# Folding the pool matrix into the u-slab weights with float16-pair products, and the reordered schedule of the first token tile

A Trainium2 kernel in Tile, reviewed for correctness before it was run.

## The reference

~~~python
import math
import jax, jax.numpy as jnp
from jax import lax
import numpy as np
D_MODEL = 1024
BATCH = 1
SEQ = 4096
DEPTH = 1
D_MIX = D_MODEL
D_ATTN = D_MIX // 2
D_POOL = D_MIX - D_ATTN
HEAD_DIM = 64
N_Q_HEADS = D_ATTN // HEAD_DIM
N_KV_HEADS = 2
Q_PER_KV = N_Q_HEADS // N_KV_HEADS
D_KV = N_KV_HEADS * HEAD_DIM
WINDOW = 128
BLOCK = 128
N_BUCKETS = 32
MAX_DISTANCE = 128
POOL_WINDOWS = (2, 4, 8, 16)
N_POOL_GROUPS = len(POOL_WINDOWS)
POOL_GROUP = D_POOL // N_POOL_GROUPS
D_IN = 2 * D_ATTN + 2 * D_KV + 2 * D_POOL
EPS = 1e-6
NEG = -1e30
kernel_name = "hymba_bidir_swa_pool_hybrid"
def rmsnorm(x, g):
    xf = x.astype(jnp.float32)
    y = xf * lax.rsqrt(jnp.mean(xf * xf, axis=-1, keepdims=True) + EPS)
    return (y * g.astype(jnp.float32)).astype(x.dtype)
def t5_bucket(rel):
    nb = N_BUCKETS // 2
    max_exact = nb // 2
    ret = jnp.where(rel > 0, nb, 0)
    n = jnp.abs(rel)
    nf = jnp.maximum(n, 1).astype(jnp.float32)
    large = max_exact + (jnp.log(nf / max_exact) / math.log(MAX_DISTANCE / max_exact)
                         * (nb - max_exact)).astype(jnp.int32)
    large = jnp.minimum(large, nb - 1)
    return ret + jnp.where(n < max_exact, n, large)
def banded_attention(q, k, v, rel_bias, sink):
    B, S = q.shape[0], q.shape[1]
    nb = S // BLOCK
    qb = q.reshape(B, nb, BLOCK, N_KV_HEADS, Q_PER_KV, HEAD_DIM)
    pad = ((0, 0), (BLOCK, BLOCK), (0, 0), (0, 0))
    kp = jnp.pad(k, pad).reshape(B, nb + 2, BLOCK, N_KV_HEADS, HEAD_DIM)
    vp = jnp.pad(v, pad).reshape(B, nb + 2, BLOCK, N_KV_HEADS, HEAD_DIM)
    kw = jnp.concatenate([kp[:, :-2], kp[:, 1:-1], kp[:, 2:]], axis=2)
    vw = jnp.concatenate([vp[:, :-2], vp[:, 1:-1], vp[:, 2:]], axis=2)
    scale = HEAD_DIM ** -0.5
    s = jnp.einsum('bnqkgd,bnskd->bnkgqs', qb, kw).astype(jnp.float32) * scale
    qi = jnp.arange(BLOCK)[:, None]
    kj = jnp.arange(3 * BLOCK)[None, :]
    rel = (kj - BLOCK) - qi
    bias = rel_bias.astype(jnp.float32)[t5_bucket(rel)]
    bias = jnp.transpose(bias, (2, 0, 1)).reshape(N_KV_HEADS, Q_PER_KV, BLOCK, 3 * BLOCK)
    key_pos = jnp.arange(nb)[:, None] * BLOCK - BLOCK + jnp.arange(3 * BLOCK)[None, :]
    valid = (jnp.abs(rel) <= WINDOW)[None] & ((key_pos >= 0) & (key_pos < S))[:, None, :]
    s = jnp.where(valid[None, :, None, None], s + bias[None, None], NEG)
    sk = sink.astype(jnp.float32).reshape(1, 1, N_KV_HEADS, Q_PER_KV, 1, 1)
    m = jnp.maximum(jnp.max(s, axis=-1, keepdims=True), sk)
    p = jnp.exp(s - m)
    p = p / (jnp.sum(p, axis=-1, keepdims=True) + jnp.exp(sk - m))
    o = jnp.einsum('bnkgqs,bnskd->bnqkgd', p.astype(v.dtype), vw)
    return o.reshape(B, S, N_Q_HEADS * HEAD_DIM)
def multiscale_pool(u, pool_w, pool_scale):
    B, S, _ = u.shape
    uf = u.astype(jnp.float32)
    c = jnp.concatenate([jnp.zeros((B, 1, D_POOL), jnp.float32), jnp.cumsum(uf, axis=1)], axis=1)
    t = jnp.arange(S)
    outs = []
    for gi, w in enumerate(POOL_WINDOWS):
        left = w // 2
        right = w - 1 - left
        lo = jnp.maximum(t - left, 0)
        hi = jnp.minimum(t + right + 1, S)
        sl = slice(gi * POOL_GROUP, (gi + 1) * POOL_GROUP)
        cg = c[..., sl]
        mean = (cg[:, hi] - cg[:, lo]) / (hi - lo).astype(jnp.float32)[None, :, None]
        outs.append(mean - uf[..., sl])
    y = jnp.stack(outs, axis=2)
    y = jnp.einsum('bsgc,gcd->bsgd', y, pool_w.astype(jnp.float32)).reshape(B, S, D_POOL)
    return (y * pool_scale.astype(jnp.float32)).astype(u.dtype)
def setup_inputs(seed: int = 0) -> dict:
    key = jax.random.key(seed)
    ks = jax.random.split(key, 10)
    f32 = jnp.float32
    x = jax.random.normal(ks[0], (BATCH, SEQ, D_MODEL), f32)
    pre_norm_g = 1.0 + 0.05 * jax.random.normal(ks[1], (DEPTH, D_MODEL), f32)
    w_in = jax.random.normal(ks[2], (DEPTH, D_MODEL, D_IN), f32) * D_MODEL ** -0.5
    rel_bias = 0.5 * jax.random.normal(ks[3], (N_BUCKETS, N_Q_HEADS), f32)
    attn_sink = 0.5 * jax.random.normal(ks[4], (DEPTH, N_Q_HEADS), f32)
    pool_w = jax.random.normal(ks[5], (DEPTH, N_POOL_GROUPS, POOL_GROUP, POOL_GROUP), f32) * POOL_GROUP ** -0.5
    pool_scale = 1.0 + 0.1 * jax.random.normal(ks[6], (DEPTH, D_POOL), f32)
    w_out = jax.random.normal(ks[7], (DEPTH, D_MIX, D_MODEL), f32) * D_MIX ** -0.5
    post_norm_g = 1.0 + 0.05 * jax.random.normal(ks[8], (DEPTH, D_MODEL), f32)
    return {"x": x, "pre_norm_g": pre_norm_g, "w_in": w_in, "rel_bias": rel_bias,
            "attn_sink": attn_sink, "pool_w": pool_w, "pool_scale": pool_scale,
            "w_out": w_out, "post_norm_g": post_norm_g}
def reference(x, pre_norm_g, w_in, rel_bias, attn_sink, pool_w, pool_scale, w_out, post_norm_g):
    B, S, _ = x.shape
    splits = [D_ATTN, D_ATTN + D_KV, D_ATTN + 2 * D_KV,
              2 * D_ATTN + 2 * D_KV, 2 * D_ATTN + 2 * D_KV + D_POOL]
    for l in range(DEPTH):
        h = rmsnorm(x, pre_norm_g[l])
        proj = jnp.einsum('bsd,de->bse', h, w_in[l])
        q, k, v, g_a, u_p, g_p = jnp.split(proj, splits, axis=-1)
        q = q.reshape(B, S, N_Q_HEADS, HEAD_DIM)
        k = k.reshape(B, S, N_KV_HEADS, HEAD_DIM)
        v = v.reshape(B, S, N_KV_HEADS, HEAD_DIM)
        a = banded_attention(q, k, v, rel_bias, attn_sink[l]) * jax.nn.silu(g_a)
        p = multiscale_pool(u_p, pool_w[l], pool_scale[l]) * jax.nn.silu(g_p)
        mixed = jnp.einsum('bse,ed->bsd', jnp.concatenate([a, p], axis=-1), w_out[l])
        x = x + rmsnorm(mixed, post_norm_g[l])
    return x
_drawn_inputs = setup_inputs
def setup_inputs(seed=0):
    import zlib
    import numpy as np
    out = dict(_drawn_inputs(seed))
    spreads = {}
    factors = {'attn_sink': 8.0}
    for name, (base, spread) in spreads.items():
        noise = np.random.default_rng([zlib.crc32(name.encode()), seed]).standard_normal(out[name].shape)
        drawn = base * np.exp(spread * noise) if base else spread * noise
        out[name] = __import__('jax').numpy.asarray(drawn.astype(out[name].dtype))
    for name, factor in factors.items():
        out[name] = (out[name] * factor).astype(out[name].dtype)
    return out
~~~

## The kernel before

This version passed the check below.

Parts that the change does not touch are left out, as marked.

~~~python
from contextlib import ExitStack
import numpy as np
import concourse.bass as bass
import concourse.tile as tile
from concourse import mybir
from concourse._compat import with_exitstack
F32 = mybir.dt.float32
F16 = mybir.dt.float16
BF16 = mybir.dt.bfloat16
I32 = mybir.dt.int32
AF = mybir.ActivationFunctionType
ALU = mybir.AluOpType
PSUM = bass.MemoryType.PSUM
DRAM = bass.MemoryType.DRAM
P = 128
S = 4096
D = 1024
KT = D // P
T = 512
NM = S // T
NB = S // P
BPM = T // P
NH = 8
PT_BUFS = 3
QH = 64
PN_BUFS = 2
QR = 32
NK = 2 * P + QR
NC = 3 * P + 1
BW = 3 * P + 2
W_BUFS = 6
EPS = 1e-6
NEG = -1e30
NF = 4 * P
FR = 32
A_GP, A_GA, A_U = 0, 4, 8
B_K, B_V, B_Q = 0, 1, 2
SB = 12
O11, O12, O21, O22, OT1, OT2, OT4, OT3 = range(8)
HK = KT // 2
UT = 2 * P
NU = S // UT
H_SCALE = 2.0**9
HALF = 2 * P
X_SQ = 1.0 / (D**0.5 * H_SCALE)
W_SCALE = 2.0**14
QKV_EVAC = 2.0**-13
UP_EVAC = 2.0**-35
GA_SCALE = 2.0**-35
P_SCALE = 2.0**14
@with_exitstack
def hybrid_layer(ctx: ExitStack, tc, io, out):
    nc = tc.nc
    ctx.enter_context(nc.allow_low_precision("float16 pairs that carry a float32"))
    const = ctx.enter_context(tc.tile_pool(name="const", bufs=1))
    comm = ctx.enter_context(tc.tile_pool(name="comm", bufs=2))
    dram = ctx.enter_context(tc.tile_pool(name="dram", bufs=1, space=DRAM))
    gemm = ctx.enter_context(tc.tile_pool(name="gemm", bufs=1, space=PSUM))
    banks = [0]
    def bank(name):
        banks[0] += 1
        return gemm.tile([P, T], F32, name=name, tag=f"acc{banks[0] % 3}")
    g_pre = const.tile([P, KT], F32, name="g_pre")
    nc.sync.dma_start(g_pre, io["g_pre"])
    mhalf = const.tile([P, 1], F32, name="mhalf")
    nc.vector.memset(mhalf, -0.5)
    raw = const.tile([P, W_BUFS, D], F32, name="raw")
    yflat = const.tile([P, NH * BW + D], F32, name="ybig")
    ybig = yflat[:, : 4 * D].rearrange("p (s d) -> p s d", s=4)
    xt = const.tile([P, 3, 2, 2, HK, HALF], F16, name="xt")
    raw16 = raw.rearrange("p s d -> p (s d)").bitcast(F16)
    wa = const.tile([P, 3, 2, 7 * HK, HALF], F16, name="wa")
    wa_rows = wa.rearrange("p q a (s k) c -> p (q a) s (k c)", s=7)
# ... lines 74 to 76 left out
    wq_a = raw16[:, 7 * D : 11 * D].rearrange("p (s a j k c) -> p s a j k c", s=2, a=2, j=2, k=HK)
    kk = [raw.rearrange("p s d -> p (s d)")[:, 22 * UT + UT * i : 23 * UT + UT * i] for i in range(2)]
    bias = yflat[:, : NH * BW].rearrange("p (h k) -> p h k", h=NH)
    gpost = yflat[:, NH * BW :]
    sc = const.tile([P, 18], F32, name="sc")
    isc = const.tile([P, 18], F32, name="isc")
    cg = const.tile([P, 8], F32, name="cg")
    usc = const.tile([P, 4], F32, name="usc")
    cga = const.tile([P, 2], F32, name="cga")
    invc = const.tile([P, NH], F32, name="invc")
    negc = const.tile([P, NH], F32, name="negc")
    nsink = const.tile([P, NH], F32, name="nsink")
    rowsc = const.tile([P, KT], F32, name="rowsc")
    sigma = const.tile([P, 1], F32, name="sigma")
    epss = const.tile([P, 1], F32, name="epss")
    psc = const.tile([P, 4], F32, name="psc")
# ... lines 93 to 106 left out
    FIRST = {
# ... lines 108 to 110 left out
    f_row = dram.tile([NH, 512], F32, name="f_row")
    f_scr = dram.tile([NH, FR + 1, NF], F32, name="f_scr")
    x_scr = dram.tile([NU, P, 2, 2, HK, HALF], F16, name="x_scr")
    rs_scr = dram.tile([NM, T], F32, name="rs_scr")
    yp_scr = dram.tile([NB, P, 4, P], F32, name="yp_scr")
    ga_scr = dram.tile([NB, P, 4, P], F32, name="ga_scr")
    w_scr = dram.tile([8, P, 2, HK, 512], F16, name="w_scr")
    kv_scr = dram.tile([8, P, 2, 512], F16, name="kv_scr")
    wq_scr = dram.tile([8, P, 2, 2, 512], F16, name="wq_scr")
    y_scr = dram.tile([NM, 2, P, 2, 2, HK, HALF], F16, name="y_scr")
    def load_wo(o):
        nc.sync.dma_start(wo[o], w_scr[o].rearrange("p w (h k) c -> p w h k c", h=2))
    def scale_pow(dst, n2, floor, top, op=ALU.add):
        m2 = comm.tile([P, 1], F32, name="m2", tag="m2")
        nc.vector.tensor_reduce(out=m2, in_=n2, axis=mybir.AxisListType.X, op=op)
        m3 = comm.tile([P, 1], F32, name="m3", tag="m3")
        nc.vector.tensor_scalar(
            out=m3, in0=m2, scalar1=floor, scalar2=2.0 / (top * top), op0=ALU.max, op1=ALU.mult
        )
        m4 = comm.tile([P, 1], F32, name="m4", tag="m4")
        nc.vector.tensor_scalar(
            out=m4.bitcast(I32), in0=m3.bitcast(I32), scalar1=24, scalar2=127,
            op0=ALU.logical_shift_right, op1=ALU.bitwise_xor,
        )
        nc.vector.tensor_scalar(
            out=m4.bitcast(I32), in0=m4.bitcast(I32), scalar1=23, scalar2=None,
            op0=ALU.logical_shift_left,
        )
        n = dst.shape[1]
        nc.vector.tensor_scalar(
            out=dst, in0=m4 if n == 1 else m4.to_broadcast([P, n]), scalar1=2.0**63, scalar2=None,
            op0=ALU.mult,
        )
    with ExitStack() as actx:
        pa = actx.enter_context(tc.tile_pool(name="pa", bufs=2))
        pa1 = actx.enter_context(tc.tile_pool(name="pa1", bufs=1))
        psa = actx.enter_context(tc.tile_pool(name="psa", bufs=2, space=PSUM))
        ones16 = pa1.tile([P, P], BF16, name="ones16")
        nc.vector.memset(ones16, 1.0)
        ones32 = pa1.tile([P, P], F32, name="ones32")
        nc.vector.memset(ones32, 1.0)
        cbig = pa1.tile([P, 8, T], F32, name="cbig")
        edge = pa1.tile([P, 4, 16], F32, name="edge")
        pw = pa1.tile([P, 4, P], F32, name="pw")
        wsq = pa1.tile([P, 18], F32, name="wsq")
        osq = pa1.tile([P, KT], F32, name="osq")
        raw_free, c_free = list(range(W_BUFS)), list(range(8))
        def c_get():
            return c_free.pop(0)
        E = mybir.EngineType
        now = [0.0]
        plan = []
        def due(t, fn, *args):
            plan.append((t, len(plan), fn, args))
        x_p, rs_t = {}, {}
        def first_use():
            nc.scalar.activation(pa1.tile([P, 1], F32, name="dummya"), mhalf, AF.Silu)
        def x_load(b):
            nc.sync.dma_start(ybig[:, b], io["x"][b * P : (b + 1) * P, :])
        def x_square(b, eng=None, src=None):
            junk = pa.tile([P, D], BF16, name=f"jk{b}", tag="sq")
            m, i = divmod(b, BPM)
            if i == 0:
                rs_t[m] = pa.tile([P, 2, BPM], F32, name=f"ssq{m}", tag="ssq")
            acc = rs_t[m][:, 0, i : i + 1]
            src = ybig[:, b] if src is None else src
            if eng is None:
                nc.scalar.activation(junk, src, AF.Square, scale=X_SQ, accum_out=acc)
            else:
                eng.tensor_tensor_reduce(
                    out=junk, in0=src, in1=src, scale=X_SQ**2, scalar=0.0,
                    op0=ALU.mult, op1=ALU.add, accum_out=acc,
                )
        def x_scale(m, i, n=1):
# ... lines 185 to 188 left out
            nc.gpsimd.tensor_tensor(
                out=r, in0=s, in1=mhalf if n == 1 else mhalf.to_broadcast([P, n]), op=ALU.pow
            )
        def x_pair(b):
            return (
                cbig[:, 2 * b : 2 * b + 2].rearrange("p a d -> p (a d)").bitcast(F16)
                .rearrange("p (s a d) -> p s a d", s=2, a=2)
            )
        def x_high(b):
            nc.scalar.activation(
                x_pair(b)[:, :, 0], ybig[:, b].rearrange("p (s d) -> p s d", s=2), AF.Copy,
                scale=rs_t[0][:, 1, b : b + 1],
            )
        def x_low(b):
            p = x_pair(b)
            nc.vector.scalar_tensor_tensor(
                out=p[:, :, 1], in0=ybig[:, b].rearrange("p (s d) -> p s d", s=2),
                scalar=rs_t[0][:, 1, b : b + 1], in1=p[:, :, 0], op0=ALU.mult, op1=ALU.subtract,
            )
        def x_turn(b):
            h, i = divmod(b, 2)
            nc.sync.dma_start(
                xt[:, h].rearrange("p s a k t -> p (s a k) t")[:, :, i * P : (i + 1) * P],
                x_pair(b).rearrange("p s a d -> p (s a d)"), transpose=True,
            )
        XB, WB, YB = (2, 1, 0), (0, 2, 1), (1, 0, 2)
# ... lines 215 to 220 left out
        PLACE = {
# ... lines 222 to 224 left out
        def x_nat(b):
            xn_t[b] = pa.tile([P, D], F32, name=f"xn{b}", tag="xn")
            nc.sync.dma_start(xn_t[b], io["x"][b * P : (b + 1) * P, :])
        def x_nat_square(b):
            x_square(b, None, xn_t.pop(b))
        def rs_row(m):
            nc.sync.dma_start(rs_scr[m].rearrange("(b p) -> p b", p=P), rs_t[m][:, 1])
        def rs_spread(m):
            rb_t[m] = pa1.tile([P, T], F32, name=f"rb{m}", tag="rb")
            nc.sync.dma_start(
                rb_t[m], rs_scr[m].rearrange("(o t) -> o t", o=1).to_broadcast([P, T])
            )
        def y_view(i):
            return ybig[:, i].rearrange("p (k t) -> p k t", k=HK)
        def y_load(m, i):
            h, s = divmod(i, 2)
            t0 = m * T + h * HALF
            nc.sync.dma_start(
                y_view(i),
                io["xT"][s * 512 : s * 512 + 512, t0 : t0 + HALF].rearrange(
                    "(k p) t -> p k t", p=P
                ),
            )
        def y_scale(m, i, eng=nc.vector):
            h = i // 2
            r = rb_t[m][:, h * HALF : (h + 1) * HALF].rearrange("p (o t) -> p o t", o=1)
            eng.tensor_tensor(
                out=y_view(i), in0=y_view(i), in1=r.to_broadcast([P, HK, HALF]), op=ALU.mult
            )
        def x_hi(m, name):
            c, w, i = PLACE[name]
            nc.scalar.copy(couple(m, c)[:, w, 0], y_view(i))
        def x_lo(m, name, eng=nc.vector):
            c, w, i = PLACE[name]
            o = couple(m, c)
            eng.tensor_tensor(out=o[:, w, 1], in0=y_view(i), in1=o[:, w, 0], op=ALU.subtract)
        def x_sum(name, eng=nc.vector):
            o, a, b, op = {
                "S1": (Y22, Y21, Y22, ALU.add), "S3": (Y21, Y11, Y21, ALU.subtract),
                "S2": (Y11, Y22, Y11, ALU.subtract), "S4": (Y12, Y12, Y11, ALU.subtract),
            }[name]
            eng.tensor_tensor(out=ybig[:, o], in0=ybig[:, a], in1=ybig[:, b], op=op)
        def x_store(m, h):
            if m and h:
# ... lines 269 to 273 left out
        def cast(m, name, t):
            due(t, x_hi, m, name)
            due(t + 1.2, x_lo, m, name)
        w_t, n2_t, sq_t = {}, {}, {}
        gg = pa.tile([P, KT, P], BF16, name="gg", tag="yt")
        gb = g_pre.rearrange("p (k o) -> p k o", o=1).to_broadcast([P, KT, P])
        def raw_get(key):
            w_t[key] = raw_free.pop(0)
            return raw[:, w_t[key]]
        def raw_of(key):
            if w_t[key] >= W_BUFS:
                i = 2 * (w_t[key] - W_BUFS)
                return cbig[:, i : i + 2].rearrange("p a d -> p (a d)")
            return raw[:, w_t[key]]
        def raw_k(key):
            return raw_of(key).rearrange("p (k c) -> p k c", k=KT)
        raw_wait = []
        def raw_put(key, ready=False):
            if w_t[key] >= W_BUFS:
                i = 2 * (w_t.pop(key) - W_BUFS)
                c_free.extend((i, i + 1))
                return
            raw_free.insert(0 if ready else len(raw_free), w_t.pop(key))
            if raw_wait:
                raw_load(*raw_wait.pop(0))
        def raw_load(key, src):
            if raw_free:
                nc.sync.dma_start(raw_get(key), src)
            else:
                raw_wait.append((key, src))
        def w_load(si, src):
            raw_load(si, src.rearrange("p k c -> p (k c)"))
        def w_load_c(si, i):
            w_t[si] = W_BUFS + i
            nc.sync.dma_start(raw_of(si), io["w_a"][si].rearrange("p k c -> p (k c)"))
        def gain_square():
            nc.vector.tensor_tensor(out=gg, in0=gb, in1=gb, op=ALU.mult)
        def w_fold(si):
            nc.vector.tensor_tensor(out=raw_k(si), in0=raw_k(si), in1=gb, op=ALU.mult)
        def w_fold_act(si, part):
            for k in range(4 * part, 4 * part + 4):
                nc.scalar.activation(
                    raw_k(si)[:, k], raw_k(si)[:, k], AF.Copy, scale=g_pre[:, k : k + 1]
                )
        def u_load(j):
            raw_load(("u", j), io["w_uT"][j])
        def u_prod(j, half):
            wt = raw_of(("u", j))
            pp = psa.tile([P, 4, P], F32, name=f"wup{j}_{half}", tag="wup", bufs=3)
            w_t["up", j, half] = pp
            for k in range(4):
                kk = half * 4 + k
                nc.tensor.matmul(
                    pp[:, k, :], wt[:, kk * P : (kk + 1) * P], pw[:, j], start=True, stop=True
                )
        def u_fold(j, half):
            if half == 0:
                w_t[A_U + j] = w_t.pop(("u", j))
            ks = slice(half * 4, half * 4 + 4)
            nc.vector.tensor_tensor(
                out=raw_k(A_U + j)[:, ks, :], in0=w_t.pop(("up", j, half)), in1=gb[:, ks, :],
                op=ALU.mult,
            )
        def w_square_raw(si):
            t = pa.tile([P, 2, T], F32, name=f"sq{si}", tag="gp", bufs=3)
            sq_t[si] = t.rearrange("p c t -> p (c t)").bitcast(BF16)[:, :D].rearrange(
                "p (k c) -> p k c", k=KT
            )
            nc.scalar.activation(sq_t[si], raw_k(si), AF.Square)
        def w_norm_raw(si, of):
            first = of not in n2_t
            if first:
                n2_t[of] = psa.tile([P, 2, P], F32, name=f"n2_{of}", tag="n2")
            sq = sq_t.pop(si)
            for k in range(KT):
                nc.tensor.matmul(
                    n2_t[of][:, 0 if first else 1], gg[:, k, :], sq[:, k, :],
                    start=(k == 0 and first), stop=(k == KT - 1), skip_group_check=True,
                )
        def w_square(si):
            junk = pa.tile([P, D], BF16, name=f"wj{si}", tag="sq")
            nc.scalar.activation(junk, raw_of(si), AF.Square, accum_out=wsq[:, si : si + 1])
        def norm_prod(name, rhs):
            n2_t[name] = psa.tile([P, KT], F32, name=f"n2_{name}", tag="n2")[:, : rhs.shape[1]]
            nc.tensor.matmul(n2_t[name], ones32, rhs, start=True, stop=True)
        def w_norm(si):
            norm_prod(si, wsq[:, si : si + 1])
        def pair_norm(s1):
            norm_prod(s1, wsq[:, s1 : s1 + 3 : 2])
        def w_scale(si):
            scale_pow(sc[:, si : si + 1], n2_t.pop(si), 1e-20, W_SCALE)
        def pair_scale(s1):
            n2 = n2_t.pop(s1)
            if len(n2.shape) == 3:
                scale_pow(
                    sc[:, s1 : s1 + 3 : 2], n2.rearrange("p a c -> p (a c)"), 1e-20, W_SCALE,
                    ALU.max,
                )
            else:
                scale_pow(sc[:, s1 : s1 + 3 : 2], n2, 1e-20, W_SCALE)
        def w_scaled(si):
            nc.vector.reciprocal(isc[:, si : si + 1], sc[:, si : si + 1])
        def pair_scaled(s1):
            nc.vector.reciprocal(isc[:, s1 : s1 + 3 : 2], sc[:, s1 : s1 + 3 : 2])
        def pair_gate(s1):
            nc.vector.tensor_scalar(
# ... lines 380 to 387 left out
        def gate_scale():
            nc.vector.tensor_reduce(
                out=cga[:, 0:1], in_=sc[:, A_GA : A_GA + 4], axis=mybir.AxisListType.X, op=ALU.min
            )
            nc.vector.reciprocal(cga[:, 1:2], cga[:, 0:1])
            nc.vector.tensor_scalar(
                out=cga[:, 0:1], in0=cga[:, 0:1], scalar1=GA_SCALE, scalar2=None, op0=ALU.mult
# ... lines 395 to 399 left out
        def w_high(si):
            nc.scalar.activation(w_place(si, 0), raw_k(si), AF.Copy, scale=sc[:, si : si + 1])
        def w_low(si):
            nc.vector.scalar_tensor_tensor(
                out=w_place(si, 1), in0=raw_k(si), scalar=sc[:, si : si + 1], in1=w_place(si, 0),
                op0=ALU.mult, op1=ALU.subtract,
            )
        tt_t = {}
        def t_sums(s1, eng=nc.vector):
            r1, r2 = raw_of(s1), raw_of(s1 + 2)
            b11, b21, b12, b22 = r1[:, :512], r1[:, 512:], r2[:, :512], r2[:, 512:]
            tt = tt_t[s1] = c_get(), c_get()
            t1, t2 = cbig[:, tt[0]], cbig[:, tt[1]]
            def minus(o, a, b):
                eng.tensor_tensor(out=o, in0=a, in1=b, op=ALU.subtract)
            minus(t1, b12, b11)
            minus(t2, b22, t1)
# ... lines 417 to 423 left out
        def t_src(s1, i):
            o = raw_of(s1)[:, 512 * i : 512 * i + 512] if i < 2 else cbig[:, tt_t[s1][i - 2]]
            return o.rearrange("p (k c) -> p k c", k=HK)
        def t_high(s1, i):
            nc.scalar.activation(
                t_place(s1, i, 0), t_src(s1, i), AF.Copy, scale=sc[:, s1 : s1 + 1]
            )
        def t_low(s1, i):
            nc.vector.scalar_tensor_tensor(
                out=t_place(s1, i, 1), in0=t_src(s1, i), scalar=sc[:, s1 : s1 + 1],
                in1=t_place(s1, i, 0), op0=ALU.mult, op1=ALU.subtract,
            )
            if i == 1:
# ... lines 437 to 455 left out
        KV = "kv"
# ... lines 457 to 489 left out
        def row_load():
            row_t["b"] = pa1.tile([32, NH], F32, name="rbias")
            nc.sync.dma_start(row_t["b"], io["rel_bias"])
            row_t["o"] = pa.tile([32, 512], F32, name="onehot", tag="yt")
            nc.sync.dma_start(row_t["o"], io["onehot"])
        def row_prod():
            row_t["p"] = psa.tile([NH, 512], F32, name="fp", tag="wup", bufs=3)
            nc.tensor.matmul(row_t["p"], row_t["b"], row_t["o"], start=True, stop=True)
        def row_keep():
            row_t["s"] = pa.tile([NH, 512], F32, name="fs", tag="yt")
# ... lines 500 to 507 left out
        def small_loads():
            row_t["sk"] = pa1.tile([P, NH], F32, name="sk")
# ... lines 510 to 513 left out
            row_t["m"] = pa1.tile([P, 3 * P], F32, name="mask")
# ... lines 515 to 579 left out
        def out_square(k):
            junk = pa.tile([P, D], BF16, name=f"oj{k}", tag="sq")
# ... lines 582 to 597 left out
        wo_t, wt_t = {}, {}
        def wo_load(kk):
            raw_load(("w", kk), io["w_out"][kk])
        def wo_scale(kk):
            w = raw_of(("w", kk))
            nc.scalar.activation(w, w, AF.Copy, scale=rowsc[:, kk : kk + 1])
# ... lines 604 to 645 left out
        def u_tile(m, n):
            if (m, n) not in u_t:
                u_t[m, n] = pa.tile([P, 2, T + 16], F32, name=f"u{m}_{n}", tag="u", bufs=3)
            return u_t[m, n]
        def g_tile(m, n):
            if (m, n) not in g_t:
                g_t[m, n] = pa.tile([P, 2, T], F32, name=f"gp{m}_{n}", tag="gp", bufs=3)
            return g_t[m, n]
        def ga_tile(*key):
            if key not in s_t:
                s_t[key] = pa.tile(
# ... lines 657 to 687 left out
        def pool_tile(m, j):
# ... lines 689 to 692 left out
            for lv in range(j + 1):
                n -= 1 << lv
                nxt = pa.tile([P, T + 16], F32, name=f"ws{m}_{j}_{lv}", tag="ws")
# ... lines 696 to 710 left out
            if m == NM - 1 and j > 1:
                t = pa.tile([P, D], F32, name=f"yt{m}_{j}", tag="xn")[:, :T]
            else:
                t = pa.tile([P, T], F32, name=f"yt{m}_{j}", tag="yt")
# ... lines 715 to 740 left out
        def warm_up():
            junk = psa.tile([P, 512], F32, name="warm", tag="wup", bufs=3)
# ... lines 743 to 789 left out
        QU, QP, QG = 2, 0, 1
        STEPS = (
# ... lines 792 to 795 left out
        def product(m, op, q):
            name, slot, what = STEPS[op]
            if what == "p1":
                acc_t[m, q, "a"] = gemm.tile([P, 2, HALF], F32, name=f"ch{m}_{q}", tag=f"acc{q}")
            elif what == "c11":
                acc_t[m, q, "b"] = psa.tile(
                    [P, 2, HALF], F32, name=f"pb{m}_{q}", tag="wup", bufs=3
                )
            elif what == "c22":
                acc_t[m, q, "a"] = gemm.tile([P, 2, HALF], F32, name=f"cl{m}_{q}", tag=f"acc{q}")
# ... lines 806 to 852 left out
        def plain_ga(m, n, h):
            ga_bank[n, h] = acc = (
                psa.tile([P, 2, HALF], F32, name=f"pg{n}{h}", tag="wup", bufs=3) if n
                else gemm.tile([P, 2, HALF], F32, name=f"pg{n}{h}", tag=f"acc{QG}")
            )
            i = 0
            for w in range(2):
                x = couple(m, "XW"[h])[:, w]
                for k in range(HK):
                    for wi, xi in ((0, 0), (1, 0), (0, 1)):
                        for c in range(2):
                            nc.tensor.matmul(
                                acc[:, c],
                                wa[:, QG, wi, (2 * n + w) * HK + k, c * P : (c + 1) * P],
                                x[:, xi, k, :], start=(i == 0), stop=(i > 3 * 2 * KT - 3),
                                skip_group_check=True,
                            )
                            i += 1
        def plain_gates(m, n, h):
            silus(m, QG, n, h, ga_bank[n, h])
        def ga_store(m, n, h):
            s = s_t.pop((m, n, h))
            b0 = m * BPM + 2 * h
            for b in range(2):
# ... lines 877 to 909 left out
        SLOT = 5.2
        PT = 2.62
        OP = 3 * PT
        MACRO = 7 * OP
        for t, b in ((0.0, 0), (0.1, 1), (0.3, 2), (0.4, 3)):
            due(t, x_load, b)
        for t, si in ((0.2, 0), (0.25, 2), (9.5, 1), (10.8, 3)):
            due(t, w_load, si, io["w_a"][si])
        due(20.7, lambda: nc.sync.dma_start(pw, io["pool_w"].rearrange("j p c -> p j c")))
        due(20.8, u_load, 0)
        due(20.9, u_load, 2)
        for b, (s, c, h, l) in enumerate(
            ((4.7, 5.95, 7.05, 8.15), (5.95, 7.1, 8.15, 9.4), (11.4, 12.5, 15.0, 16.4),
             (12.5, 13.6, 17.3, 18.0))
# ... lines 924 to 933 left out
        ):
            due(s, w_square_raw, si)
            due(n, w_norm_raw, si, 0)
            due(f, w_fold, si)
            due(h, w_high, si)
            due(l, w_low, si)
# ... lines 940 to 957 left out
        due(21.5, c_free_all)
        def pair_split(s1, t):
            due(t, pair_norm, s1)
            due(t + 0.4, pair_scale, s1)
            due(t + 1.1, pair_scaled, s1)
            for i, si in enumerate((s1, s1 + 2)):
                due(t + 1.4 + 1.2 * i, w_high, si)
                due(t + 2.6 + 1.3 * i, w_low, si)
            if s1 < A_U:
                due(t + 5.3, pair_gate, s1)
        def t_first(s1, t):
            due(t, t_sums, s1)
            for i in (0, 1):
                due(t + 2.8 + 0.7 * i, t_high, s1, i)
                due(t + 3.5 + 0.7 * i, t_low, s1, i)
        def t_last(s1, t):
            for i in (3, 2):
                due(t + 0.7 * (3 - i), t_high, s1, i)
                due(t + 0.7 + 0.7 * (3 - i), t_low, s1, i)
        def both(j, t, d=1.9):
            for i in range(2):
                for half in range(2):
                    due(t + d * i, u_prod, j + 2 * i, half)
                    due(t + 1.1 + 0.9 * half + d * i, u_fold, j + 2 * i, half)
        def tile0(si, t):
            due(t, mm, si)
            after0(si, t + SLOT)
            return t + SLOT
        due(20.9, w_fold, 1)
        due(22.2, w_square, 1)
        due(22.2, w_fold, 3)
        due(23.5, w_square, 3)
        pair_split(1, 25.0)
        for half in range(2):
            due(27.1, u_prod, 0, half)
            due(30.5 + 0.7 * half, u_fold, 0, half)
        t = tile0(1, 29.3)
        t_first(0, 31.9)
        due(32.0, w_square, 8)
        for half in range(2):
            due(t, u_prod, 2, half)
            due(t + 1.9 + 0.7 * half, u_fold, 2, half)
        due(34.7, u_load, 1)
        due(36.4, u_load, 3)
        due(38.0, w_square, 10)
        t = tile0(3, t + 1.9)
        t_last(0, 38.0)
        due(37.9, w_fold, 4)
        due(t + 1.3, w_square, 4)
        due(t + 4.4, w_fold, 6)
        due(t + 5.7, w_square, 6)
        pair_split(8, t)
        both(1, t + 0.4)
        due(t + 4.2, w_square, 9)
        due(t + 6.1, w_square, 11)
        t = tile0(8, t + 4.2)
        t_first(1, t - 1.5)
        due(28.0, w_load_c, 4, 2)
        due(29.0, w_load_c, 6, 3)
        pair_split(9, t - 0.1)
        t = tile0(10, t)
        t_last(1, t + 1.5)
        t = tile0(9, t)
        t_first(8, t - 1.5)
        due(t + 2.5, w_fold, 5)
        due(t + 3.8, w_square, 5)
        due(t - 1.0, w_load, 5, io["w_a"][5])
        due(t + 3.0, w_load, 7, io["w_a"][7])
        pair_split(4, t - 0.1)
        t = tile0(11, t)
        t_last(8, t + 4.0)
        due(t + 0.5, w_fold, 7)
        due(t + 1.8, w_square, 7)
        t = tile0(4, t)
        pair_split(5, t - 0.1)
        t = tile0(6, t)
        t_first(9, t + 5.5)
        t_last(9, t + 10.0)
        t = tile0(5, t)
        t1 = t = tile0(7, t)
        due(t1 - 45.0, edge_load)
        due(t1 - 10.0, x_store, 0, 0)
        due(t1 - 9.0, x_store, 0, 1)
        def x_loads(m, *ts):
            for i, (a, b) in enumerate(ts):
                due(a, x_nat, m * BPM + i)
                due(b, x_nat_square, m * BPM + i)
            due(ts[-1][1] + 1.3, x_scale, m, 0, BPM)
            due(ts[-1][1] + 3.3, rs_row, m)
        x_loads(1, (27.0, 33.0), (28.0, 35.0), (36.0, 42.0), (37.0, 44.0))
        due(t1 - 16.0, rs_spread, 1)
# ... lines 1049 to 1056 left out
        due(t1 + 6.0, x_store, 1, 1)
        for i, name in enumerate(("S1", "S3", "S2", "S4")):
            due(t1 + 4.0 + 1.25 * i, x_sum, name)
        cast(1, "S2", t1 + 9.0)
# ... lines 1061 to 1063 left out
        for i, n, h in ((0, 0, 0), (1, 1, 0), (2, 0, 1), (3, 1, 1)):
            due(t1 + 5.24 * i, plain_ga, 1, n, h)
            due(t1 + 5.24 * i + 5.4, plain_gates, 1, n, h)
            due(t1 + 5.24 * i + 6.9, ga_store, 1, n, h)
        t_first(4, t1 + 14.3)
        t_last(4, t1 + 18.5)
        t_first(5, t1 + 19.5)
        t_last(5, t1 + 24.0)
        def macro_x(m, t, op, s21, s4, s3, ys):
            cast(m, "S4", s4)
# ... lines 1074 to 1090 left out
            due(op(6) + 6.0, x_store, m + 1, 1)
            for i, name in enumerate(("S1", "S3", "S2", "S4")):
                due(T0[m + 1] - (0.8 if m == 1 else 2.86) + 1.25 * i, x_sum, name)
        def x_ahead(m, t, spread=50.0):
# ... lines 1095 to 1100 left out
        def kv_level():
            k, v = SB + B_K, SB + B_V
            lev = n2_t["lev"] = comm.tile([P, 1], F32, name="lev", tag="lev")
# ... lines 1104 to 1106 left out
        def kv_even():
            w = raw_of(SB + B_V)
            nc.scalar.activation(w, w, AF.Copy, scale=n2_t.pop("lev"))
        def kv_pair():
            k, v = SB + B_K, SB + B_V
            at_(1, 15.0, w_load, v, io["w_b"][B_V])
            at_(1, 27.0, w_fold_act, v, 0)
            at_(1, 29.6, w_fold_act, v, 1)
            at_(5, 2.0, w_load, k, io["w_b"][B_K])
            at_(5, 29.0, w_load, v, io["w_b"][B_V])
            for t, si, part in ((9.5, k, 0), (12.1, k, 1), (35.6, v, 0), (38.2, v, 1)):
                at_(5, t, w_fold_act, si, part)
            for si, m, t, n in ((v, 1, 37.9, 39.5), (k, 5, 20.0, 23.4)):
                at_(m, t, w_square, si)
                at_(m, n, w_norm, si)
                at_(m, n + 0.5, w_scale, si)
# ... lines 1123 to 1126 left out
            at_(6, 2.0, q_sums, KV)
            for g, (mm, h) in enumerate(((5, 43.3), (5, 49.3), (6, 5.4), (6, 8.0))):
                at_(mm, h, q_high, KV, g)
                at_(mm, h + 1.2, q_low, KV, g)
                at_(mm, h + 3.2, q_store, KV, g)
        def wo_rows(k, m, scale, s1, s2, *highs):
            at_(m, -10.0, wo_load, k)
            at_(m, -9.9, wo_load, HK + k)
            at_(m, scale, wo_scale, k)
            at_(m, scale + 1.1, wo_scale, HK + k)
            at_(m, s1, wo_sum1, k)
            for o, h in zip((O11, O21, OT1, OT4), highs):
# ... lines 1139 to 1144 left out
        def q_pair(c, m, d, sums, *parts):
            s1, s2 = Q1 + c, Q1 + c + 2
            at_(m, d - 9.0, w_load, s1, io["w_b"][B_Q + c])
            at_(m, d - 8.9, w_load, s2, io["w_b"][B_Q + c + 2])
            for t, si, part in ((3.4, s1, 0), (6.0, s1, 1), (8.6, s2, 0), (11.2, s2, 1)):
                at_(m, d + t, w_fold_act, si, part)
            at_(m, d + 15.0, w_square, s1)
            at_(m, d + 17.0, w_square, s2)
            at_(m, d + 23.0, pair_norm, s1)
            at_(m, d + 23.5, pair_scale, s1)
# ... lines 1155 to 1223 left out
    pb = ctx.enter_context(tc.tile_pool(name="pb", bufs=2, reuse_waits="tile"))
    pb1 = ctx.enter_context(tc.tile_pool(name="pb1", bufs=1, reuse_waits="tile"))
    ps_s = ctx.enter_context(tc.tile_pool(name="ps_s", bufs=1, space=PSUM, reuse_waits="tile"))
    ps_o = ctx.enter_context(tc.tile_pool(name="ps_o", bufs=1, space=PSUM, reuse_waits="tile"))
    RK = 3 * UT
    k_all = pb1.tile([P, 2, RK + UT], F16, name="k_all")
    wq_b.append(pb1.tile([P, 2, 2, HK, P], F16, name="wq_c"))
    p_all = pb1.tile([P, 4, BW], F32, name="p_all")
# ... lines 1232 to 1236 left out
    QUADS = ("A11", "A12", "S2", "S1", "S4", "S3", "A22")
# ... lines 1238 to 1294 left out
    s_bank = [ps_s.tile([P, 2, 512], F32, name=f"s{i}") for i in range(2)]
# ... lines 1296 to 1325 left out
    def logits(b, half, i):
        nk, lo, j0 = columns(b), keys(b)[0] * P, 2 * half
        if i == 0:
            nm_t[b, half] = pb.tile([P, 4], F32, name=f"nm{b}_{half}", tag="nm")
            den_t[b, half] = pb.tile([P, 4], F32, name=f"den{b}_{half}", tag="den")
            rd_t[b, half] = pb.tile([P, 2, 4], F32, name=f"rd{b}_{half}", tag="rd")
# ... lines 1332 to 1374 left out
    def probs(b, half, i):
        nk = len(keys(b)) * P
        if i == ORDER[0]:
            pn_t[b, half] = pb.tile(
# ... lines 1379 to 1400 left out
    ORDER = (0, 2, 1, 3)
# ... lines 1402 to 1496 left out
    def proj_k(u, i):
        kv_t[u] = gemm.tile([P, 2, UT], F32, name=f"kv{u}", tag=f"acc{i}")
# ... lines 1499 to 1524 left out
    def v_tile(u):
        v_t[u] = pb.tile([P, 2, 2, P], F16, name=f"vv{u}", tag="v", bufs=3)
# ... lines 1527 to 1532 left out
    KV_STEPS = {
# ... lines 1534 to 1537 left out
    def kv_product(m, what, bank, onto=None):
        name, slot = KV_STEPS[what]
        if onto is None:
            kv_t[m, "kv", what] = (
                ps_o.tile([P, UT], F32, name=f"k{what}_{m}", tag="o") if bank == "o"
                else gemm.tile([P, UT], F32, name=f"k{what}_{m}", tag=f"acc{bank}")
# ... lines 1544 to 1578 left out
    def high_v(u, m, src):
        v = vt_t[u] = pb.tile([P, 2, UT], F16, name=f"vt{u}", tag="vt", bufs=1)
# ... lines 1581 to 1592 left out
    def q_acc(key, bank):
        kv_t[key] = gemm.tile([P, 2, UT], F32, name="aq" + "_".join(map(str, key)), tag=f"acc{bank}")
# ... lines 1595 to 1610 left out
    def q_tile(u, half):
        q_t[u, half] = pb.tile([P, 2, 2, UT], F16, name=f"q{u}_{half}", tag=f"q{half}", bufs=1)
# ... lines 1613 to 1628 left out
    def q_keep(m):
        kq[m, 1] = pb.tile([P, 2, UT], F32, name=f"kq1_{m}", tag="kq1", bufs=1)
        nc.scalar.mul(kq[m, 1], kv_t[m, "p1"], QKV_EVAC)
    def q_join(m, what, i, o):
        if o == 2 and what == "p5":
            kq[m, 2] = pb.tile([P, 2, UT], F32, name=f"kq2_{m}", tag="kq2", bufs=1)
# ... lines 1635 to 1647 left out
    def values_cut(b, bank):
        o_ps = ps_o.tile([P, 4, P], F32, name=f"o{b}", tag="o")
        p_ps = gemm.tile([P, 512], F32, name=f"ob{b}", tag=f"acc{bank}")
# ... lines 1651 to 1678 left out
    def values(b, bank=None):
# ... lines 1680 to 1683 left out
        o_ps = o_t[b] = ps_o.tile([P, 4, P], F32, name=f"o{b}", tag="o")
# ... lines 1685 to 1703 left out
    def gate_side(b, side):
        if side:
            at[b] = pb.tile([P, 4, P], F32, name=f"at{b}", tag="at")
# ... lines 1707 to 1712 left out
    def gate(b):
        if isinstance(o_t[b], tuple):
            return gate_side(b, 0)
        at[b] = pb.tile([P, 4, P], F32, name=f"at{b}", tag="at")
# ... lines 1717 to 1722 left out
    def high(u, name, f):
        if u:
            tag = {"12": "s1"}.get(name, name)
            y = pb.tile([P, 4, 2, P], F16, name=f"y{name}_{u}", tag=f"y{tag}", bufs=1)
# ... lines 1727 to 1747 left out
    def pool_in(u, i):
        yf[u, i] = pb.tile([P, 4, P], F32, name=f"yf{i}_{u}", tag=f"yf{i}", bufs=1)
        nc.sync.dma_start(yf[u, i], yp_scr[rb(2 * u + i)])
    def sum1(u):
        yf[u, 2] = pb.tile([P, 4, P], F32, name=f"s1_{u}", tag="s1", bufs=1)
# ... lines 1753 to 1768 left out
    LO, HI = slice(0, 512), slice(512, D)
    last_z = {}
    def last_product(i, name, o, c, first):
        if first:
            n = {(1, 0): 0, (1, 1): 2, (0, 0): 1}.get((i, c))
            last_z[i, c] = (
                gemm.tile([P, 512], F32, name=f"z{i}{c}", tag=f"acc{n}") if n is not None
# ... lines 1776 to 1792 left out
    def last_square(i, c):
        junk = pb.tile([P, 512], BF16, name=f"jkz{i}{c}", tag="junk", bufs=1)
# ... lines 1795 to 1798 left out
    def product(u, name, o, tag, acc=None):
        y = y_t.pop((u, name))
        if acc is None:
            z_t[u, tag] = gemm.tile([P, 512], F32, name=f"m{name}_{u}", tag=f"acc{tag}")
# ... lines 1803 to 1811 left out
    def open_unit(u):
        if u > 1:
            mo_t[u] = [pb.tile([P, D], F32, name=f"mo{u}_0", tag="mo0", bufs=2)]
# ... lines 1815 to 1818 left out
        ss_t[u] = pb.tile([P, 4], F32, name=f"ss{u}", tag="ss")
# ... lines 1820 to 1822 left out
    def open_second(u):
        mo_t[u].append(pb.tile([P, D], F32, name=f"mo{u}_1", tag="mo1", bufs=1))
    def square(u, i, c, bank=None):
        junk = pb.tile([P, 512], BF16, name=f"jkb{u}_{i}{c}", tag="junk", bufs=1)
# ... lines 1827 to 1845 left out
    def mean(u, i):
        ss = ss_t[u]
        ms = pb.tile([P, 1], F32, name=f"ms{u}_{i}", tag="ms")
# ... lines 1849 to 1852 left out
        rs_t[u, i] = pb.tile([P, 1], F32, name=f"rs{u}_{i}", tag="rs")
# ... lines 1854 to 1872 left out
    dummy = pb1.tile([P, 1], F32, name="dummy")
# ... lines 1874 to 1904 left out
    M, MK = 2.6, 1.3
# ... lines 1906 to 2115 left out
    V, G = nc.vector, nc.gpsimd
# ... lines 2117 to 2234 left out
    E = mybir.EngineType
# ... lines 2236 to 2256 left out
def kernel(x, pre_norm_g, w_in, rel_bias, attn_sink, pool_w, pool_scale, w_out, post_norm_g):
# ... lines 2258 to 2286 left out
    io = {
        n: nc.dram_tensor(f"in_{n}", a.shape, mybir.dt.from_np(a.dtype), kind="ExternalInput").ap()
        for n, a in arrays.items()
    }
    out = nc.dram_tensor("out_0", (S, D), F32, kind="ExternalOutput").ap()
# ... lines 2292 to 2296 left out
~~~

## The change

The weight product `w_uT @ pool_w` ran as float32 matmuls. The change scales each u slab and the pool matrices by powers of two taken from their norms, splits both into float16 high and low parts, and forms the product from three float16 matmuls. The inverse scale is applied in `u_fold`. The slabs are staged in `ybig`, which is idle between the x blocks and the first `y_load`, so they no longer hold `raw` slots. The opening schedule is rearranged so that gate slabs 4 and 6 fill the time in which the second u pair is prepared.

~~~diff
--- before.py
+++ after.py
@@ -151,8 +151,11 @@
         nc.vector.memset(ones32, 1.0)
         cbig = pa1.tile([P, 8, T], F32, name="cbig")
         edge = pa1.tile([P, 4, 16], F32, name="edge")
         pw = pa1.tile([P, 4, P], F32, name="pw")
+        pw16 = pa1.tile([P, 4, 2, P], F16, name="pw16")
+        usq = pa1.tile([P, 6], F32, name="usq")
+        up = pa1.tile([P, 2, 5], F32, name="up")
         wsq = pa1.tile([P, 18], F32, name="wsq")
         osq = pa1.tile([P, KT], F32, name="osq")
         raw_free, c_free = list(range(W_BUFS)), list(range(8))
         def c_get():
@@ -315,25 +318,84 @@
                 nc.scalar.activation(
                     raw_k(si)[:, k], raw_k(si)[:, k], AF.Copy, scale=g_pre[:, k : k + 1]
                 )
         def u_load(j):
-            raw_load(("u", j), io["w_uT"][j])
+            nc.sync.dma_start(ybig[:, j // 2], io["w_uT"][j])
+        def pw_square(c):
+            junk = pa.tile([P, D], BF16, name=f"pj{c}", tag="sq")[:, : 2 * P]
+            nc.scalar.activation(
+                junk.rearrange("p (j c) -> p j c", j=2), pw[:, c::2], AF.Square,
+                accum_out=usq[:, 3 * c + 2 : 3 * c + 3],
+            )
+        def u_square(j):
+            junk = pa.tile([P, D], BF16, name=f"uj{j}", tag="sq")
+            i = 3 * (j % 2) + j // 2
+            nc.scalar.activation(
+                junk, ybig[:, j // 2], AF.Square, accum_out=usq[:, i : i + 1]
+            )
+        def u_norm(c):
+            norm_prod(("u", c), usq[:, 3 * c : 3 * c + 3])
+        def u_scale(c):
+            s, back = up[:, c, :3], up[:, c, 3:]
+            nc.vector.tensor_scalar(
+                out=s, in0=n2_t.pop(("u", c)), scalar1=1e-20, scalar2=2.0 / (W_SCALE * W_SCALE),
+                op0=ALU.max, op1=ALU.mult,
+            )
+            nc.vector.tensor_scalar(
+                out=s.bitcast(I32), in0=s.bitcast(I32), scalar1=24, scalar2=127,
+                op0=ALU.logical_shift_right, op1=ALU.bitwise_xor,
+            )
+            nc.vector.tensor_scalar(
+                out=s.bitcast(I32), in0=s.bitcast(I32), scalar1=23, scalar2=None,
+                op0=ALU.logical_shift_left,
+            )
+            nc.vector.tensor_scalar(
+                out=s, in0=s, scalar1=2.0**63, scalar2=None, op0=ALU.mult
+            )
+        def u_back(c):
+            s, back = up[:, c, :3], up[:, c, 3:]
+            nc.vector.tensor_tensor(
+                out=back, in0=s[:, :2], in1=s[:, 2:3].to_broadcast([P, 2]), op=ALU.mult
+            )
+            nc.vector.reciprocal(back, back)
+        def pw_high(c):
+            nc.scalar.activation(pw16[:, c::2, 0], pw[:, c::2], AF.Copy, scale=up[:, c, 2:3])
+        def pw_low(c):
+            nc.vector.scalar_tensor_tensor(
+                out=pw16[:, c::2, 1], in0=pw[:, c::2], scalar=up[:, c, 2:3],
+                in1=pw16[:, c::2, 0], op0=ALU.mult, op1=ALU.subtract,
+            )
+        def u_pair(j):
+            return ybig[:, 2 + j // 2].bitcast(F16).rearrange("p (a d) -> p a d", a=2)
+        def u_high(j):
+            i = j // 2
+            nc.scalar.activation(
+                u_pair(j)[:, 0], ybig[:, j // 2], AF.Copy, scale=up[:, j % 2, i : i + 1]
+            )
+        def u_low(j):
+            i = j // 2
+            nc.vector.scalar_tensor_tensor(
+                out=u_pair(j)[:, 1], in0=ybig[:, j // 2], scalar=up[:, j % 2, i : i + 1],
+                in1=u_pair(j)[:, 0], op0=ALU.mult, op1=ALU.subtract,
+            )
         def u_prod(j, half):
-            wt = raw_of(("u", j))
             pp = psa.tile([P, 4, P], F32, name=f"wup{j}_{half}", tag="wup", bufs=3)
             w_t["up", j, half] = pp
             for k in range(4):
-                kk = half * 4 + k
-                nc.tensor.matmul(
-                    pp[:, k, :], wt[:, kk * P : (kk + 1) * P], pw[:, j], start=True, stop=True
-                )
+                d = (half * 4 + k) * P
+                for n, (a, b) in enumerate(((0, 0), (0, 1), (1, 0))):
+                    nc.tensor.matmul(
+                        pp[:, k, :], u_pair(j)[:, a, d : d + P], pw16[:, j, b],
+                        start=(n == 0), stop=(n == 2),
+                    )
         def u_fold(j, half):
             if half == 0:
-                w_t[A_U + j] = w_t.pop(("u", j))
+                raw_get(A_U + j)
             ks = slice(half * 4, half * 4 + 4)
-            nc.vector.tensor_tensor(
-                out=raw_k(A_U + j)[:, ks, :], in0=w_t.pop(("up", j, half)), in1=gb[:, ks, :],
-                op=ALU.mult,
+            i = 3 + j // 2
+            nc.vector.scalar_tensor_tensor(
+                out=raw_k(A_U + j)[:, ks, :], in0=w_t.pop(("up", j, half)),
+                scalar=up[:, j % 2, i : i + 1], in1=gb[:, ks, :], op0=ALU.mult, op1=ALU.mult,
             )
         def w_square_raw(si):
             t = pa.tile([P, 2, T], F32, name=f"sq{si}", tag="gp", bufs=3)
             sq_t[si] = t.rearrange("p c t -> p (c t)").bitcast(BF16)[:, :D].rearrange(
@@ -987,34 +1049,52 @@
         due(22.2, w_square, 1)
         due(22.2, w_fold, 3)
         due(23.5, w_square, 3)
         pair_split(1, 25.0)
-        for half in range(2):
-            due(27.1, u_prod, 0, half)
-            due(30.5 + 0.7 * half, u_fold, 0, half)
-        t = tile0(1, 29.3)
-        t_first(0, 31.9)
-        due(32.0, w_square, 8)
-        for half in range(2):
-            due(t, u_prod, 2, half)
-            due(t + 1.9 + 0.7 * half, u_fold, 2, half)
-        due(34.7, u_load, 1)
-        due(36.4, u_load, 3)
-        due(38.0, w_square, 10)
-        t = tile0(3, t + 1.9)
-        t_last(0, 38.0)
-        due(37.9, w_fold, 4)
-        due(t + 1.3, w_square, 4)
-        due(t + 4.4, w_fold, 6)
-        due(t + 5.7, w_square, 6)
-        pair_split(8, t)
-        both(1, t + 0.4)
-        due(t + 4.2, w_square, 9)
-        due(t + 6.1, w_square, 11)
-        t = tile0(8, t + 4.2)
-        t_first(1, t - 1.5)
+        def u_split(c, s, h):
+            for j, d in ((c, 0.0), (c + 2, 1.2)):
+                due(s + d, u_square, j)
+                due(h + 0.5 + d, u_high, j)
+                due(h + 1.6 + d, u_low, j)
+            due(s + 2.4, u_norm, c)
+            due(s + 2.5, u_scale, c)
+            due(h, pw_high, c)
+            due(h + 0.5, pw_low, c)
+            due(h + 3.2, u_back, c)
+        for c in range(2):
+            due(27.1 + 0.5 * c, pw_square, c)
+        u_split(0, 28.2, 31.5)
+        u_split(1, 39.0, 43.0)
+        due(34.0, u_load, 1)
+        due(35.2, u_load, 3)
+        t = tile0(1, 28.3)
+        for j in (0, 2):
+            for half in range(2):
+                due(t + 0.2 * j, u_prod, j, half)
+                due(t + 1.5 + 0.7 * half + 0.7 * j, u_fold, j, half)
+        t_first(0, 37.0)
+        t = tile0(3, t + 2.8)
+        due(32.0, w_fold, 4)
+        due(33.3, w_square, 4)
+        due(34.5, w_fold, 6)
+        due(35.8, w_square, 6)
         due(28.0, w_load_c, 4, 2)
         due(29.0, w_load_c, 6, 3)
+        pair_split(4, t - 5.0)
+        due(40.5, w_square, 8)
+        due(41.7, w_square, 10)
+        t = tile0(4, t)
+        for j in (1, 3):
+            for half in range(2):
+                due(t + 0.2 * j, u_prod, j, half)
+                due(t + 0.8 + 0.7 * half + 0.7 * j, u_fold, j, half)
+        t = tile0(6, t + 2.8)
+        pair_split(8, t - 5.0)
+        t = tile0(8, t)
+        due(t - 4.2, w_square, 9)
+        due(t - 2.6, w_square, 11)
+        t_last(0, t - 5.0)
+        t_first(1, t - 1.5)
         pair_split(9, t - 0.1)
         t = tile0(10, t)
         t_last(1, t + 1.5)
         t = tile0(9, t)
@@ -1022,16 +1102,13 @@
         due(t + 2.5, w_fold, 5)
         due(t + 3.8, w_square, 5)
         due(t - 1.0, w_load, 5, io["w_a"][5])
         due(t + 3.0, w_load, 7, io["w_a"][7])
-        pair_split(4, t - 0.1)
         t = tile0(11, t)
         t_last(8, t + 4.0)
         due(t + 0.5, w_fold, 7)
         due(t + 1.8, w_square, 7)
-        t = tile0(4, t)
-        pair_split(5, t - 0.1)
-        t = tile0(6, t)
+        pair_split(5, t + 3.0)
         t_first(9, t + 5.5)
         t_last(9, t + 10.0)
         t = tile0(5, t)
         t1 = t = tile0(7, t)
~~~

## The check

The check is the build for the chip, then a run in the instruction-level simulator with its race detector on. The run must end, and the outputs must be finite and agree with the reference within bounds. The ways it can end:

A. it passes
B. a data race: two accesses to the same memory (SBUF, PSUM or DRAM) that nothing orders, a PSUM bank conflict among them
C. a semaphore race: a wait that different increments can meet, or an increment or clear that is not ordered with a wait and can change what the wait sees
D. deadlock or hang: instructions wait on each other for ever, whether the build finds the cycle, the simulator stops, or the run times out
E. NaN or inf turns up in an output or on the way
F. wrong values: finite, but they differ from the reference by more than the check allows
G. a read of memory that was never written or still holds another tile's data, or an access out of bounds
H. the build refuses the kernel: no space, an operand or instruction that the hardware rules do not allow, or a check of the builder such as low-precision accumulation
I. the chip stops the program with an error

## The review, before the run

Order is the main risk. Each `due(t, fn)` is presumably emitted in order of t. Tile then protects the order it is given, so a read emitted before its write simply takes the old bytes. Every visible step of the old schedule is consistent under that reading.

**First u pair.** `u_split(0, 28.2, 31.5)` gives:
- `u_square` at 28.2 and 29.4, `u_norm` at 30.6, `u_scale` at 30.7.
- `pw_high` at 31.5, `pw_low` at 32.0.
- `u_high(0)` at 32.0, `u_low(0)` at 33.1.
- `u_high(2)` at 33.2, `u_low(2)` at 31.5+1.6+1.2 = 34.3.
- `u_back` at 34.7.

`t = tile0(1, 28.3)` returns 33.5. `due(t + 0.2 * j, u_prod, j, half)` puts `u_prod(0)` at 33.5, which is good, and `u_prod(2)` at 33.9. That is 0.4 before `u_low(2)`.

The (1, 0) term of `u_prod(2)` reads `u_pair(2)[:, 1]`, the upper half of `ybig[:, 3]`. Those bytes still hold float32 x from `x_load(3)`. They belong to the same `yflat` tile and were written, so neither an ownership check nor a race detector objects.

Read as float16, the low half-word of a float32 has exponent 31 about once in 32. A column summed over 128 partitions avoids that with probability (31/32)^128, about 2%. Almost every even output row of `pp` becomes NaN or inf. `u_fold` carries it into slab 10, `w_square(10)` into `wsq`, and the all-ones `pair_norm(8)` to every partition.

**Second u pair.** The lows are at 44.6 and 45.8, the products at 46.9 and 47.3, `u_back` at 46.2, and the first fold at 48.2. This is consistent.

**Slabs 5 and 7.** Tracing on, `tile0(3)` ends at 41.5, `tile0(4)` at 46.7, `tile0(6)` at 54.7, `tile0(8)` at 59.9, `tile0(10)` at 65.1, `tile0(9)` at 70.3 and `tile0(11)` at 75.5. `pair_split(5, t + 3.0)` starts at 78.5, so `w_high(5)` is at 79.9 and `w_low(7)` at 82.4. But `t = tile0(5, t)` issues `mm(5)` at 75.5 and `mm(7)` at 80.7. Both read `wa` before their weights exist, and `pair_gate(5)` at 83.8 is late too. The removed `tile0(4)` and `tile0(6)` calls used to supply that 10.4 gap.

**PSUM.** `pp` is one bank. Each k finishes its three matmuls before the next start, so clearing written bits, as the Trainium skill's "PSUM — Partial Sum Buffer" describes, only touches closed groups. Safe.

**`wup` slots.** Four tiles are opened on three buffers before any fold. The fourth waits for `u_fold(0,0)`, which does not depend on `u_low(2)`. The scheduler can run that fold while `u_low(2)` waits, so no deadlock is expected.

**`ybig` reuse.** Loads of u 1 and 3 at 34.0 and 35.2 follow `u_low` at 33.1 and 34.3. x blocks 2 and 3 are last read at 16.4 and 18.0. Safe.

**`raw` slots.** Slabs 0 to 3 use four. `raw_get(8)` and `raw_get(10)` at 35.0 and 36.4 take the other two. `t_first(0, 37.0)` should free two by 41.2, ahead of 48.2 and 49.6. Safe as far as shown.

**Numerics.** Norm scaling to 2^14 keeps highs inside float16. Three terms keep roughly 22 bits. `back` inverts the product of the two scales. The bit arithmetic copies `scale_pow`. Sound.

**Space.** `pw16` adds 2 KiB per partition to a nearly full SBUF. The total cannot be settled from the visible lines.

The least trusted place is the pair of early reads: `u_prod(2)` ahead of `u_low(2)`, and `mm(5)` ahead of `pair_split(5)`. The first already yields non-finite values from initialised bytes.

A 5%, B 1%, C 1%, D 5%, E 58%, F 8%, G 12%, H 9%, I 1%

Forecast: E

## The result

The version deadlocked.

~~~text
DeadlockException: Deadlock detected!
Tile wup2_1_534 (needed by I-535, InstMatmult from kernel.py::386) is waiting for a slot of tag 'wup' of pool 'psa' (bufs=3); all of that tag's slots are held by wup0_0_495, wup0_1_508, wup2_0_521.
If the tiles on a line above must be live at the same time, raise bufs= for their tag or give some of them another tag.
  line 2369, in kernel: with tile.TileContext(nc, schedule_with_timeline_sim=True) as tc:
~~~

## The repair

A later version passed the same check. Against the failing version:

~~~diff
--- before.py
+++ after.py
@@ -1056,20 +1056,20 @@
                 due(h + 0.5 + d, u_high, j)
                 due(h + 1.6 + d, u_low, j)
             due(s + 2.4, u_norm, c)
             due(s + 2.5, u_scale, c)
             due(h, pw_high, c)
             due(h + 0.5, pw_low, c)
             due(h + 3.2, u_back, c)
         for c in range(2):
             due(27.1 + 0.5 * c, pw_square, c)
-        u_split(0, 28.2, 31.5)
-        u_split(1, 39.0, 43.0)
+        u_split(0, 27.6, 30.4)
+        u_split(1, 38.5, 42.0)
         due(34.0, u_load, 1)
         due(35.2, u_load, 3)
         t = tile0(1, 28.3)
         for j in (0, 2):
             for half in range(2):
                 due(t + 0.2 * j, u_prod, j, half)
                 due(t + 1.5 + 0.7 * half + 0.7 * j, u_fold, j, half)
         t_first(0, 37.0)
         t = tile0(3, t + 2.8)
@@ -1081,42 +1081,42 @@
         due(29.0, w_load_c, 6, 3)
         pair_split(4, t - 5.0)
         due(40.5, w_square, 8)
         due(41.7, w_square, 10)
         t = tile0(4, t)
         for j in (1, 3):
             for half in range(2):
                 due(t + 0.2 * j, u_prod, j, half)
                 due(t + 0.8 + 0.7 * half + 0.7 * j, u_fold, j, half)
-        t = tile0(6, t + 2.8)
-        pair_split(8, t - 5.0)
-        t = tile0(8, t)
+        pair_split(8, t - 3.5)
+        t = tile0(8, t + 2.8)
         due(t - 4.2, w_square, 9)
         due(t - 2.6, w_square, 11)
         t_last(0, t - 5.0)
         t_first(1, t - 1.5)
         pair_split(9, t - 0.1)
         t = tile0(10, t)
         t_last(1, t + 1.5)
+        due(t - 1.0, w_load, 5, io["w_a"][5])
+        due(t + 3.0, w_load, 7, io["w_a"][7])
         t = tile0(9, t)
         t_first(8, t - 1.5)
         due(t + 2.5, w_fold, 5)
         due(t + 3.8, w_square, 5)
-        due(t - 1.0, w_load, 5, io["w_a"][5])
-        due(t + 3.0, w_load, 7, io["w_a"][7])
         t = tile0(11, t)
-        t_last(8, t + 4.0)
-        due(t + 0.5, w_fold, 7)
-        due(t + 1.8, w_square, 7)
-        pair_split(5, t + 3.0)
+        due(t - 1.0, w_fold, 7)
+        due(t + 0.3, w_square, 7)
+        pair_split(5, t + 0.6)
+        t = tile0(6, t)
+        t_last(8, t + 0.5)
         t_first(9, t + 5.5)
         t_last(9, t + 10.0)
-        t = tile0(5, t)
+        t = tile0(5, t + 1.2)
         t1 = t = tile0(7, t)
         due(t1 - 45.0, edge_load)
         due(t1 - 10.0, x_store, 0, 0)
         due(t1 - 9.0, x_store, 0, 1)
         def x_loads(m, *ts):
             for i, (a, b) in enumerate(ts):
                 due(a, x_nat, m * BPM + i)
                 due(b, x_nat_square, m * BPM + i)
             due(ts[-1][1] + 1.3, x_scale, m, 0, BPM)
~~~

## Which parts matter

Each of these was run through the same check:

- only the part of the repair at lines 1065 to 1066 (from `u_split(0, 28.2, 31.5)`) of the failing version: read memory that it had not written, or went out of bounds ("RuntimeError: Attempt to read data for sbuf tensor wa_73 (id: 11) accessed memory that's uninitialized")
- only the part of the repair at lines 1090 to 1092 (from `t = tile0(6, t + 2.8)`) of the failing version: deadlocked, as before
- only the part of the repair at lines 1100 to 1100 (from `t = tile0(9, t)`) of the failing version: was refused by the build ("IndexError: pop from empty list /   line 1302, in hybrid_layer: fn(*args) /   line 528, in q_high: s = q_get(("qo", c, g))")
- the repair without its part at lines 1065 to 1066 (from `u_split(0, 28.2, 31.5)`) of the failing version: deadlocked, as before
- the repair without its part at lines 1090 to 1092 (from `t = tile0(6, t + 2.8)`) of the failing version: passed the check
- the repair without its part at lines 1104 to 1113 (from `due(t - 1.0, w_load, 5, io["w_a"][5])`) of the failing version: was refused by the build ("IndexError: pop from empty list /   line 1301, in hybrid_layer: fn(*args) /   line 528, in q_high: s = q_get(("qo", c, g))")

## Why

The cause is one emission order, set by `u_split(0, 28.2, 31.5)` against `t = tile0(1, 28.3)`. The second u slab is multiplied before its low half is written.

**Times from the code**
- `tile0(1, 28.3)` returns 33.5.
- `u_prod(0, 0)` and `u_prod(0, 1)` are due at 33.5. `u_prod(2, 0)` and `u_prod(2, 1)` are due at 33.9.
- `u_high(2)` is due at 31.5 + 0.5 + 1.2 = 33.2.
- `u_low(2)` is due at 31.5 + 1.6 + 1.2 = 34.3, and `u_back(0)` at 34.7.
- The folds of `wup0_0`, `wup0_1`, `wup2_0` and `wup2_1` are due at 35.0, 35.7, 36.4 and 37.1.

**How the wait closes**
1. The name `wup{j}_{half}` identifies the tiles. The three holders `wup0_0`, `wup0_1` and `wup2_0` come first in code order. The waiter `wup2_1` is the fourth, and all four precede every fold. With `bufs=3`, `wup2_1` needs one fold to finish.
2. `u_low(2)` comes after both products of slab 2 in code order. It writes `u_pair(2)[:, 1]`, which their (1, 0) terms read. It must therefore wait for `u_prod(2, 1)`, which waits for the slot.
3. The earliest release is `u_fold(0, 0)`, on the vector engine. It stands behind `u_low(2)` in code order.

The third link is not fully settled. The vector engine may have kept `u_fold(0, 0)` behind `u_low(2)`. Or `u_back(0)`, which supplies the fold's scalar, may have been held. The repair moves both before 33.9, so no run separates the two.

**What removes it**
The part at lines 1065 to 1066 does. With `u_split(0, 27.6, 30.4)`, `u_low(2)` falls at 33.2 and `u_back(0)` at 33.6, both before 33.9. That part alone ended the deadlock, and the repair without it deadlocked as before. This is a cure: the product now follows the write it needs.

Four tiles are still opened before any fold in the repaired code, and it passes. The tile count alone was therefore not the fault. More buffers, as the message suggests, would leave the product ahead of the write it needs (not run). The `u_split(1, ...)` line was changed with it but not tested alone; its old lows, at 44.6 and 45.8, already preceded products at 46.9 and 47.3.

**A second fault behind the first**
With only that part applied, the run stopped on uninitialised `wa_73`. The arithmetic points to slabs 5 and 7. `mm(5)` is due at 75.5 and `mm(7)` at 80.7, while `pair_split(5, t + 3.0)` puts `w_high(5)` at 79.9 and `w_low(7)` at 82.4.

The repair issues `pair_split(5, t + 0.6)` at 70.9, places `tile0(6, t)` next, and starts slab 5 at 76.7. By then `w_low(7)`, at 74.8, has been emitted.

**The other parts**
- Lines 1090 to 1092 are not needed for the check: the repair without them passed. Its visible lines would then call `tile0(6, ...)` twice.
- Line 1100 and lines 1104 to 1113 belong together: one adds the loads of slabs 5 and 7, the other removes the old ones. Both refused runs had the added loads without the removal, so the loads were issued twice. That probably exhausts a free list, which would fit the `IndexError`. Those two refusals therefore say little about the deadlock.

## On a chip

The build refuses the kernel, so this deadlock never reaches a chip. By the code, if the slot had been free, the early products would have multiplied old x bytes as float16, and `mm(5)` would have read `wa` before its weights were written; neither was run on a chip.

## The review in hindsight

The review found the decisive inversion: `u_prod(2)` at 33.9, "0.4 before `u_low(2)`". It also found the second fault, `mm(5)` ahead of `pair_split(5)`, which fits the partial run that stopped on uninitialised `wa_73`. It named the cause but chose E.

The step that went wrong is under `wup` slots: "The fourth waits for `u_fold(0,0)`, which does not depend on `u_low(2)`. The scheduler can run that fold while `u_low(2)` waits, so no deadlock is expected." It assumed without checking that the scheduler would lift the fold over a blocked vector instruction that precedes it in code order, and that `u_back(0)`, due at 34.7, was free as well.

The review already held the numbers for the cycle. Four `wup` tiles stand against `bufs=3`. `u_low(2)` overwrites what the fourth tile's matmuls read, and every fold is emitted after `u_low(2)`. The review did carry the wait of `u_low(2)` into the slot count, but dismissed it on that unchecked assumption and ranked the early read as a numerical matter.

A slot deadlock is found when the kernel is built, before any NaN could be computed. Even if the E argument was sound in itself, D needed more than 5%.

## What to carry to other kernels

When a schedule is driven by emission times, list each producer and consumer of a buffer by time. A consumer emitted too early reads old bytes and also makes the late producer wait for it. Where such an inversion is found, follow that wait into the slot count: if more tiles of a tag are opened than `bufs` before the first release, the late producer waits for work on a tile that has no slot, and the releases stand behind that producer, treat a deadlock at build as likely. Fix the order rather than the buffer count, and check the rest of the moved schedule too, since here the deadlock hid a read of weights not yet written.
